# A change to a kernel

A Trainium2 kernel in raw Bass. Each change is traced through the code before it is run; then its result is given, and at the end why.

## The inputs

From the reference program:

~~~python
D_MODEL = 1024
BATCH = 1
SEQ = 512
DEPTH = 1
HEAD_DIM = 64
MIX_WIDTH = D_MODEL
ATTN_WIDTH = MIX_WIDTH // 2
ATTN_Q_HEADS = ATTN_WIDTH // HEAD_DIM
ATTN_KV_HEADS = 2
KV_WIDTH = ATTN_KV_HEADS * HEAD_DIM
WINDOW = 128
ATTN_BLOCK = 128
RWKV_WIDTH = MIX_WIDTH // 4
RWKV_HEADS = RWKV_WIDTH // HEAD_DIM
DECAY_LORA = 64
ICLR_LORA = 64
RWKV_LN_EPS = 64e-5
GLA_VAL_WIDTH = MIX_WIDTH // 4
GLA_HEADS = 4
GLA_VAL_DIM = GLA_VAL_WIDTH // GLA_HEADS
GLA_KEY_WIDTH = GLA_VAL_WIDTH // 2
GLA_KEY_DIM = GLA_KEY_WIDTH // GLA_HEADS
GLA_GATE_LORA = 16
GLA_GATE_NORMALIZER = 16.0
GLA_CHUNK = 64
IN_SPLITS = (ATTN_WIDTH, KV_WIDTH, KV_WIDTH, ATTN_WIDTH,
             3 * RWKV_WIDTH, RWKV_WIDTH,
             GLA_KEY_WIDTH, GLA_KEY_WIDTH, GLA_VAL_WIDTH, GLA_VAL_WIDTH)
IN_WIDTH = 2 * ATTN_WIDTH + 2 * KV_WIDTH + 4 * RWKV_WIDTH + 2 * GLA_KEY_WIDTH + 2 * GLA_VAL_WIDTH
NORM_EPS = 1e-6
DEPTH_2 = 2
N_META = 16
BLOCK_Q = 128
ROPE_THETA = 10000.0
RMS_EPS = 1e-6
def setup_inputs(seed=0):
    out = dict(first_inputs(seed))
    for name, value in second_inputs(seed + 1).items():
        if name != "x":
            out[name + "_2"] = value
    return out
def setup_inputs(seed=0):
    import zlib
    import numpy as np
    out = dict(_drawn_inputs(seed))
    spreads = {}
    factors = {'attn_sinks': 4.357,
     'rwkv_mu_w': 8.0,
     'rwkv_a0': 4.001,
     'rwkv_k_k': 5.165,
     'rwkv_k_a': 2.887,
     'rwkv_ln_w': 3.394,
     'rwkv_ln_b': 4.687,
     'gla_gk_b': 3.448,
     'gla_norm_w': 3.373,
     'da_lambda_q1_2': 8.0,
     'da_subln_2': 3.265,
     'dsa_norm_2': 4.327,
     'dsa_idx_k_norm_2': 5.623,
     'ffn_norm_2': 2.877,
     'ffn_conv_b_2': 2.923}
    for name, (base, spread) in spreads.items():
        noise = np.random.default_rng([zlib.crc32(name.encode()), seed]).standard_normal(out[name].shape)
        drawn = base * np.exp(spread * noise) if base else spread * noise
        out[name] = __import__('jax').numpy.asarray(drawn.astype(out[name].dtype))
    for name, factor in factors.items():
        out[name] = (out[name] * factor).astype(out[name].dtype)
    return out
~~~

## The kernel

This version passes the check below. Parts that the changes do not touch are left out, as marked.

~~~python
import math
from contextlib import ExitStack
import numpy as np
from concourse import mybir
P = 128
D = 1024
KT = D // P
T1 = 512
META = 16
T2 = T1 + META
HALF = T2 // 2
KEEP = META - 4
# ... lines 13 to 17 left out
RAW = 4
SPLIT = 2
# ... lines 20 to 36 left out
N_OUT = 8
N_DA = 24
# ... lines 39 to 45 left out
S_DA = S_OUT1 + N_OUT
# ... lines 47 to 54 left out
def build(nc, ins, out_t):
# ... lines 56 to 62 left out
    def sb(name, shape, dt=F32):
        return ctx.enter_context(nc.sbuf_tensor(name, shape, dt))
    def sem(name):
        return ctx.enter_context(nc.semaphore(name))
    class Steps:
        def __init__(self, eng, counter):
            self.eng, self.counter, self.n = eng, counter, 0
        def did(self, ins):
            ins.then_inc(self.counter, 1)
            self.n += 1
            return ins
        def settle(self):
            self.eng.wait_ge(self.counter, self.n)
        def link(self, ins):
            self.did(ins)
            self.settle()
# ... lines 79 to 82 left out
    ones = sb("ones", [P, P])
# ... lines 84 to 86 left out
    rs = sb("rs", [P, T2])
# ... lines 88 to 90 left out
    stat2 = sb("stat2", [P, 8])
# ... lines 92 to 100 left out
    hn_raw = first.enter_context(nc.sbuf_tensor("hn_raw", [P, KT * (T2 + 1)], F32))
    hn1 = hn_raw[:, 0:KT * T2].rearrange("p (k t) -> p k t", k=KT)
# ... lines 103 to 180 left out
    cr.at = max(cr.at, g_end)
# ... lines 182 to 205 left out
    rmask = first.enter_context(nc.sbuf_tensor("rmask", [P, 5 * 64], F32))
    lvlmask = first.enter_context(nc.sbuf_tensor("lvlmask", [P, 6, 64], F32))
    glamask = first.enter_context(nc.sbuf_tensor("glamask", [P, 7, T1 // 2], U8))
    diagmask = first.enter_context(nc.sbuf_tensor("diagmask", [P, P], U8))
    gblock = first.enter_context(nc.sbuf_tensor("gblock", [P, 256], F32))
    reset64 = first.enter_context(nc.sbuf_tensor("reset64", [P, T1], F32))
    reset128 = first.enter_context(nc.sbuf_tensor("reset128", [P, T1], F32))
    first.close()
    rounded = ExitStack()
    class Overlay:
        def __init__(self):
            self.at = 0
        def take(self, name, at, dims):
            if at > self.at:
                rounded.enter_context(nc.sbuf_tensor("ahead_of_" + name, [P, at - self.at], F32))
            self.at = at + int(np.prod(dims))
            return rounded.enter_context(nc.sbuf_tensor(name, [P, *dims], F32R))
# ... lines 223 to 228 left out
    rounded.close()
    ARENA2 = 29376
    raw = sb("raw", [P, RAW, KT * P])
    w_hi = sb("w_hi", [P, SPLIT, KT * P], F32R)
    w_lo = sb("w_lo", [P, SPLIT, KT * P], F32R)
    hn_hi = sb("hn_hi", [P, KT, T2], F32R)
    hn_lo = sb("hn_lo", [P, KT, T2], F32R)
    sq = sb("sq", [P, 2, T2])
    second = ExitStack()
    arena2 = second.enter_context(nc.sbuf_tensor("arena2", [P, ARENA2], F32))
    cb = Carve(arena2, ARENA2)
    cosT = cb.take(T2)
    sinT = cb.take(T2)
    kz = cb.take(8, T2)
# ... lines 243 to 248 stand in the diff
    prob_buf = cb.take(4, 2, T2)
    prob_flat = prob_buf.rearrange("p a b t -> p (a b) t")
    ki2 = prob_flat[:, 3, :]
    sel = prob_flat[:, 4:8, :]
    assert cb.at <= ARENA2 - 8 * 2 * T2 - 5 * 1024
    cb.at = ARENA2 - 8 * 2 * T2 - 5 * 1024
    vtok = cb.take(5, 1024)
    qz = cb.take(8, 2, T2)
# ... lines 257 to 273 left out
    second.close()
    heads_out = ExitStack()
    heads_out.enter_context(nc.sbuf_tensor("ahead_of_o_lo", [P, 2 * T2], F32))
    o_lo = heads_out.enter_context(nc.sbuf_tensor("o_lo", [P, KT, T2], F32R))
# ... lines 278 to 283 stand in the diff
    a_lo = third.enter_context(nc.sbuf_tensor("a_lo", [P, FT, T2], F32R))
    u_in = third.enter_context(nc.sbuf_tensor("u_in", [P, 4, T2 + 2], F32))
    u_c = third.enter_context(nc.sbuf_tensor("u_c", [P, 4, T2], F32))
    third.close()
# ... lines 288 to 296 left out
    raw_loaded = [sem(f"raw_loaded{r}") for r in range(RAW)]
    names = """once_dve once_pe once_act r_sums r_pointwise r_inputs r_norm_pe r_norm_dve r_norm_act slot_used params_in x_in consts_in meta_in out_stored dve_step act_step
        c_in c_silu x_in_2 cond_in ada_copied ada_cols lora_in gate_in gate_used norm_sq norm_sum norm_var norm_std hn_ready shift_diff lora_scaled
        lora_done in1_evac zeroed zero_cols
        s1_scores s1_soft s1_exp s1_prob s1_trans s1_pt s1_pv s1_out v1_trans v1_tok
        g_absz g_ln g_cum g_diff tables_in g_exp g_lvl g_score g_taken g_zero g_tr g_trc g_qk g_sc g_sd g_ops g_ost g_osq g_osum g_ovar g_ostd g_oinv g_orow g_done
                   r_prod r_masked r_tokps r_toksb
        r_n0 r_nready r_tps r_tsb r_xps x_upd r_wps r_wsb r_wtsb r_mps r_msb r_ups r_usb r_kps r_sps r_ssb r_dps r_dsb r_yps r_ysb
# ... lines 305 to 311 stand in the diff
    block = ctx.enter_context(nc.Block())
    def bank(b, n=T1):
        return psum[:, b, 0:n]
    def pair(g, parts=P):
# ... lines 316 to 324 left out
    def in_bank(item):
        return bank(item % 8 if item < ALONE else 4 + (item - ALONE) % 2)
# ... lines 327 to 343 left out
    def ring_hi(n):
        return ring_r[:, n % SPLIT, :]
    def ring_lo(n):
        return ring_r[:, SPLIT + n % SPLIT, :]
    MIX_ORDER = (0, 1, 2, 3, 6, 7, 4, 5)
    OUT_BANKS = (2, 6, 1, 5, 3, 7, 0, 4)
# ... lines 350 to 361 left out
    def y1(g):
        return y1_buf[:, g, :]
# ... lines 364 to 415 left out
    def hn_base(v):
        return KT * (v + 1)
    POOL_SLOTS = range(S_DSA + 3, S_DSAO + 2)
    def split_of(n):
        if n in POOL_SLOTS:
# ... lines 421 to 426 stand in the diff
        return prob1(0) if v == 2 else u_c[:, 0, :]
    def square(v, k):
        if k == 0:
            return square_sum(v)
        return prob1(1 + k % 2) if v == 2 else sq[:, k % 2, :]
    def tensor_block2(pe):
# ... lines 433 to 439 stand in the diff
        def both(g, w, x, j, k, first, last, parts=ALL):
            for a, (lo, hi) in enumerate(parts):
                o = psum[:, 2 * (g % 3) + a, 0:hi - lo]
                mm(o, w[0][:, j, :], x[0][:, k, lo:hi], start=first, stop=False)
                mm(o, w[0][:, j, :], x[1][:, k, lo:hi], start=False, stop=False)
                ins_ = mm(o, w[1][:, j, :], x[0][:, k, lo:hi], start=False, stop=last)
            return ins_
        def norm_sum(v, parts=ALL):
            pe.wait_ge(S["sq_used"], (KT - 1) * (v - 1))
            for a, (lo, hi) in enumerate(parts):
                last = mm(psum[:, 6 + a, 0:hi - lo], ones[:, :], square_sum(v)[:, lo:hi], start=True, stop=True)
            last.then_inc(S["norm_sum"], 1)
        def project(s0, groups, v, free, after=None, parts=ALL, between=None):
            for g in groups:
                w = slot(s0 + g)
                free(g)
                for k in range(KT):
                    if g == 0:
                        pe.wait_ge(S["hn_ready"], hn_base(v) + k + 1)
                    last = both(g, w, (hn_hi, hn_lo), k, k, k == 0, k == KT - 1, parts)
                    if k == KT - 1:
                        last.then_inc(S["slot_used"], 1)
                    if between:
                        between(g, k)
                if g == 0:
                    norm_sum(v, parts)
                if after:
                    after(g)
# ... lines 468 to 475 left out
        def dsa_attention():
            def scores(v):
# ... lines 478 to 480 left out
                if p is None:
                    for a in range(2):
                        for g in range(4):
                            last = mm(psum[32 * g:32 * g + 32, 2 * (v % 2) + a, 0:HALF], qlast[:, 4 * n + g, :],
# ... lines 485 to 599 left out
        def output_transposes(j):
            pe.wait_ge(S["hd_done"], j + 2)
            if j >= 2:
                pe.wait_ge(S["o_split"], j - 1)
# ... lines 604 to 608 left out
        def da_output():
# ... lines 610 to 617 left out
            for k in range(KT):
                pe.wait_ge(S["o_split"], k + 1)
                for g in range(2):
                    last = both(g, w[g], (o_hi, o_lo), k, k, k == 0, k == KT - 1)
                    if k == KT - 1:
                        last.then_inc(S["slot_used"], 1)
                if k + 2 < KT:
                    output_transposes(k + 2)
        def residual(s0, base, first_free, parts=ALL, first=0):
            for g in range(first, KT):
                w = slot(s0 + g)
# ... lines 629 to 632 left out
                for k in range(KT):
                    if g == 0:
                        pe.wait_ge(S["o_split"], base // 2 + k + 1)
                    last = both(g, w, (o_hi, o_lo), k, k, k == 0, k == KT - 1, parts)
                last.then_inc(S["slot_used"], 1)
        def residual_read(g, base):
            pe.wait_ge(S["res_done"], base + (7, 8, 6)[g])
        def ffn(i, v, s_up, s_down, base, up_parts=ALL, down_parts=ALL):
# ... lines 641 to 645 left out
            project(s_up, range(N_UP), v, free, parts=up_parts)
            n = s_down
            for g in range(KT):
# ... lines 649 to 652 left out
                for part in range(3):
                    w = slot(n)
                    for k in range(8 * part, min(8 * part + 8, FT)):
                        if g == 0:
                            pe.wait_ge(S["a_ready"], FT * i + k + 1)
                        last = both(g, w, (a_hi, a_lo), k % 8, k, k == 0, k == FT - 1, down_parts)
                    last.then_inc(S["slot_used"], 1)
                    n += 1
        pe.wait_ge(S["once_dve"], 1)
        mm(psum[:, 0, 0:2], ones[:, :], stat2[:, 0:2], start=True, stop=True).then_inc(S["once_pe"], 1)
        pe.wait_ge(S["once_act"], 1)
        def da_free(g):
            g -= 3
            if g < 0:
                return
            if g < 16:
                pe.wait_ge(S["rope_read"], g // 2 + 1)
            else:
                pe.wait_ge(S["v_ch"], g - 16 + 1)
# ... lines 672 to 678 stand in the diff
        pe.wait_ge(S["v_tok"], 8)
        pe.wait_ge(S["once_dve"], 2)
        da_attention()
        da_output()
        def da_o_free(g):
# ... lines 684 to 701 left out
        def index_key_sums():
            pe.wait_ge(S["once_act"], 2)
            pe.wait_ge(S["norm_var"], 5)
            for a in range(2):
                last = mm(psum[:, 6 + a, 0:HALF], ones[:, :], prob1(0)[:, a * HALF:(a + 1) * HALF], start=True, stop=True)
# ... lines 707 to 712 left out
        def index_scores(g, k):
# ... lines 714 to 723 left out
            for c in range(2):
                r = slice(64 * c, 64 * c + 64)
                last = mm(idx_bank(u, c), qi_sb[r, p, n * P:n * P + TILES[n][1]], ki2[r, META:keys(n)], start=True, stop=True)
# ... lines 727 to 734 left out
        project(S_DSA, range(N_DSA), 4, dsa_free, dsa_after, between=index_scores)
# ... lines 736 to 745 left out
        norm_sum(6, OUTPUT)
    def pool_block2(pool):
        g = nc.gpsimd
        def weight_rest(n):
            pool.wait_ge(S["w_hi_done"], n - S_SPLIT + 1)
            w = (n - S_DA) % SPLIT
            g.tensor_tensor(w_lo[:, w, :], raw[:, (n - S_DA) % RAW, :], w_hi[:, w, :].bitcast(F32), ALU.subtract).then_inc(S["w_split_p"], 1)
        def output_rests(base):
# ... lines 754 to 759 stand in the diff
        g.memset(qlast, 0.0).then_inc(S["zeroed"], 1)
        for n in POOL_SLOTS:
            weight_rest(n)
        output_rests(8)
    def weight_high(act, n):
        if n >= N_SLOTS:
            return
        if n < S_DA:
            act.wait_ge(S["slot_used"], n - SPLIT + 1 if n >= S_SPLIT + SPLIT else S_IN1)
            act.wait_ge(*ring_loaded(n))
            nc.scalar.activation(ring_hi(n), ring_slot(n), ACT.Copy).then_inc(S["w_hi_done"], 1)
            return
# ... lines 772 to 784 stand in the diff
            weight_high(act, n + SPLIT)
        def norm_tile(v, k, gain):
            t = tokens(v)
            if v < 6:
                A(hn_hi[:, k, t], h[:, k, t], ACT.Identity, scale=gain(k)).then_inc(S["x_hi"], 1)
            if k >= 3:
                act.wait_ge(S["sq_used"], (KT - 1) * (v - 2) + k - 2)
            A(square(v, k)[:, t], h[:, k, t], ACT.Square).then_inc(S["norm_sq"], 1)
        def norm_root(v):
            act.wait_ge(S["norm_var"], v + 1)
            A(rs[:, tokens(v)], rs[:, tokens(v)], ACT.Sqrt).then_inc(S["norm_std"], 1)
        def residual(v, s0, parts, base, gain=None):
            for g in range(KT):
                for part in range(parts):
                    ahead(s0 + parts * g + part)
                act.wait_ge(S["res_done"], base + g + 1)
                norm_tile(v, g, gain)
        def scatter(i, p, dst):
            act.wait_ge(S["rope_done"], i + 1)
            for r in range(4):
                m = 4 * p + r
                for half, src in enumerate((rope_t(i, 0), rope_t(i, 3))):
                    at = 64 * (m % 2) + 32 * half
                    act.dma_start(dst(m)[at:at + 32], src[32 * r:32 * r + 32, :]).then_inc(scattered[i % 2], 16)
        def to_tokens(j):
            act.wait_ge(S["v_tr"], 8 + j + 1)
            A(vtok[:, 0:4, j * P:(j + 1) * P], psum[:, 6, :].rearrange("p (n m) -> p n m", n=4), ACT.Copy)
            A(vtok[0:16, 4, j * P:(j + 1) * P], psum[0:16, 7, 0:P], ACT.Copy).then_inc(S["v_tok"], 1)
        def output_high(j, base, func=ACT.Copy, **kw):
            act.wait_ge(S["hd_tr"], base + j + 1)
            A(o_hi[:, j, 0:4 * P], turned(j), func, **kw).then_inc(S["o_hi"], 1)
        def last_high(layer, func=ACT.Copy, **kw):
            act.wait_ge(S["o_last_tr"], layer + 1)
            A(o_hi[:, :, 4 * P:T2], turned_last(), func, **kw).then_inc(S["o_last_hi"], 1)
        def da_attention():
# ... lines 820 to 840 left out
            def square(hd):
                item = DA_ITEMS.index(hd)
                act.wait_ge(S["a_o"], item + 1)
                if item:
                    act.wait_ge(S["hd_sum"], item)
                if hd is None:
                    A(osq[:, 4, :], otok[:, 4, 0:P], ACT.Square).then_inc(S["hd_sq"], 1)
                else:
                    A(osq[:, 0:4, :], otok[:, 0:4, hd * P:(hd + 1) * P], ACT.Square).then_inc(S["hd_sq"], 1)
            def root(batch, a, b):
                act.wait_ge(S["hd_var"], batch + 1)
                A(oroot[:, a:b], oroot[:, a:b], ACT.Sqrt).then_inc(S["hd_std"], 1)
# ... lines 853 to 871 left out
        def dsa_attention():
# ... lines 873 to 879 left out
            def copy(v):
# ... lines 881 to 884 left out
                if p is None:
                    A(pt2[:, v % 2, 0, :], psum[:, 4, :], ACT.Copy)
                    A(pt2[0:16, v % 2, 1, 0:P], psum[0:16, 5, 0:P], ACT.Copy).then_inc(S["a_pt"], 1)
                else:
                    A(pt2[:, v % 2, :, 0:keys(n)], psum[:, 4:6, 0:keys(n)], ACT.Copy).then_inc(S["a_pt"], 1)
            def high(first, end):
                for p in range(first, end):
                    act.wait_ge(S["a_o"], outputs_done(max(DSA_UNITS.index((p, 3)), LAST_AT[1])))
                    A(o_hi[:, p, :], oT[:, p, :], ACT.Copy).then_inc(S["o_hi"], 1)
# ... lines 894 to 903 left out
        def ffn(i, v, s_up):
            t = tokens(v + 1)
            def product_high(m):
                act.wait_ge(S["prod_done"], FT * i + m + 1)
                A(a_hi[:, m, t], u_c[:, (2 * m + 1) % 4, t], ACT.Copy).then_inc(S["a_hi_done"], 1)
            for g in range(N_UP):
                ahead(s_up + g)
# ... lines 911 to 919 left out
        for k in range(KT):
            act.wait_ge(S["x1_done"], k + 1)
            norm_tile(2, k, lambda k: col("da_norm", k))
        def to_plain_q(m):
            return qs[:, m // 2, :]
# ... lines 925 to 932 stand in the diff
            ahead(S_DA + 2 * i + 1)
        scatter(7, 3, to_k)
        for g in range(16, N_DA):
            ahead(S_DA + g)
        da_attention()
        residual(3, S_DAO, 1, 0, lambda k: col("ffn_norm", k))
        act.dma_start(cosT, ins["cosT"]).then_inc(S["rope_in"], 16)
        act.dma_start(sinT, ins["sinT"]).then_inc(S["rope_in"], 16)
        ffn(0, 3, S_UP0)
        residual(4, S_DOWN0, 3, 8, lambda k: col("dsa_norm", k))
        ahead(S_DSA)
        A(halves(prob1(0)), pair(0), ACT.Square).then_inc(S["once_act"], 1)
        norm_root(4)
        ahead(S_DSA + 1)
        act.wait_ge(S["once_dve"], 4)
        A(k_inv, k_inv, ACT.Sqrt).then_inc(S["once_act"], 1)
        for g in range(2, N_DSA):
            ahead(S_DSA + g)
# ... lines 951 to 968 left out
    def weight_low(ve, n):
        ve.wait_ge(S["w_hi_done"], n - S_SPLIT + 1)
        nc.vector.tensor_tensor(ring_lo(n), ring_slot(n), ring_hi(n).bitcast(F32), ALU.subtract).then_inc(S["w_split_d"], 1)
    def vector_block2(ve, st):
        V = nc.vector
        def weight_low(n):
# ... lines 975 to 989 stand in the diff
                V.tensor_tensor(square_sum(v)[:, t], square_sum(v)[:, t], square(v, k)[:, t], ALU.add).then_inc(S["sq_used"], 1)
        def norm_scale(v, between=None):
            ve.wait_ge(S["norm_sum"], v + 1)
            r = rs[:, tokens(v)]
            if v < 5:
                V.tensor_scalar(halves(r), psum[:, 6:8, 0:HALF], 1.0 / D, EPS, ALU.mult, ALU.add).then_inc(S["norm_var"], 1)
            elif v == 5:
                V.tensor_scalar(halves(r), psum[:, 6:8, 0:HALF_K], 1.0 / D, EPS, ALU.mult, ALU.add).then_inc(S["norm_var"], 1)
            else:
                V.tensor_scalar(r, psum[:, 6, 0:T1], 1.0 / D, EPS, ALU.mult, ALU.add).then_inc(S["norm_var"], 1)
            if between is not None:
                weight_low(between)
            ve.wait_ge(S["norm_std"], v + 1)
            st.link(V.reciprocal(r, r))
        def scale_tables():
            st.did(V.tensor_tensor(cosT, cosT, rs[:, :], ALU.mult))
            st.link(V.tensor_tensor(sinT, sinT, rs[:, :], ALU.mult))
        def tables_times(f):
            st.did(V.tensor_scalar(cosT, cosT, f, None, ALU.mult))
            st.link(V.tensor_scalar(sinT, sinT, f, None, ALU.mult))
        rs2 = halves(rs[:, :])
        cos2, sin2 = halves(cosT), halves(sinT)
        def rope(i, s0, g, lows=True):
            if lows and g:
                weight_low(s0 + g + 2)
            ve.wait_ge(S["slot_used"], s0 + g + 2)
# ... lines 1016 to 1022 left out
            if lows and g:
                weight_low(s0 + g + 3)
            ve.wait_ge(S["rope_read"], i + 1)
            V.tensor_tensor(rope_t(i, 0), rope_t(i, 0), rope_t(i, 1), ALU.subtract)
            V.tensor_tensor(rope_t(i, 3), rope_t(i, 3), rope_t(i, 2), ALU.add).then_inc(S["rope_done"], 1)
        def values(s0, g0, base, lows):
# ... lines 1029 to 1032 left out
            for j in range(8):
                ve.wait_ge(S["slot_used"], s0 + g0 + j + 1)
# ... lines 1035 to 1044 left out
        def output_low(j, base, gain=None):
            ve.wait_ge(S["o_hi"], base + j + 1)
            low_half(o_lo[:, j, 0:4 * P], turned(j), o_hi[:, j, 0:4 * P], gain).then_inc(S["o_split"], 1)
        def last_low(layer, gain=None):
            ve.wait_ge(S["o_last_hi"], layer + 1)
            low_half(o_lo[:, :, 4 * P:T2], turned_last(), o_hi[:, :, 4 * P:T2], gain).then_inc(S["o_last"], 1)
# ... lines 1051 to 1189 left out
        def residual(v, s0, parts, base, gain=None):
            for g in range(KT):
                for part in range(parts):
                    n = s0 + parts * g + part
                    if part < parts - 1:
                        weight_low(n + 2)
                ve.wait_ge(S["slot_used"], n + 1)
# ... lines 1197 to 1203 left out
                weight_low(n + 2)
                norm_tile(v, g, gain)
        def ffn(i, v, s_up, s_down, base, gain=None):
            if i == 0:
                st.link(V.memset(u_in[:, :, 0:2], 0.0))
            norm_scale(v, s_up + 2)
            t = tokens(v + 1)
            taps = [slice(t.start + j, T2 + j) for j in range(3)]
            def product_rest(m):
                ve.wait_ge(S["a_hi_done"], FT * i + m + 1)
                V.tensor_tensor(a_lo[:, m, t], u_c[:, (2 * m + 1) % 4, t], a_hi[:, m, t].bitcast(F32), ALU.subtract).then_inc(S["a_ready"], 1)
            for g in range(N_UP):
                n = N_UP * i + g
                ve.wait_ge(S["slot_used"], s_up + g + 1)
                if i == 0:
                    V.tensor_tensor(halves(u_in[:, g % 4, 2:T2 + 2]), pair(g), rs2, ALU.mult).then_inc(S["u_evac"], 1)
                else:
                    V.tensor_tensor(halves(u_in[:, g % 4, KEEP + 2:T2 + 2]), kept_pair(g), halves(rs[:, KEEP:T2]), ALU.mult).then_inc(S["u_evac"], 1)
                if g == 0:
                    weight_low(s_up + 3)
                elif g > 1:
                    weight_low(s_up + g + 2)
# ... lines 1226 to 1232 left out
                if g % 2:
                    ve.wait_ge(S["silu_done"], (n + 1) // 2)
                    ve.wait_ge(S["conv_done"], n + 1)
                    V.tensor_tensor(c, u_c[:, (g - 1) % 4, t], c, ALU.mult).then_inc(S["prod_done"], 1)
                elif g:
# ... lines 1238 to 1246 stand in the diff
        scaled = st.n
        for g in range(KT + 2):
            if g < KT:
                st.did(V.scalar_tensor_tensor(out=y1(g), in0=y1(g), scalar=small[:, 16 + g:17 + g], in1=rs[:, 0:T1], op0=ALU.mult, op1=ALU.mult))
# ... lines 1251 to 1269 stand in the diff
        residual(3, S_DAO, 1, 0, lambda k: col("ffn_norm", k))
        ffn(0, 3, S_UP0, S_DOWN0, 8, lambda k: col("dsa_norm", k))
        norm_scale(4, S_DSA + 2)
        ve.wait_ge(S["rope_in"], 64)
        ve.wait_ge(S["slot_used"], S_DSA + 2)
        V.tensor_scalar(halves(k_own), pair(0), col("idx_norm", 0), None, ALU.mult)
        V.tensor_scalar(halves(k_other), pair(1), col("idx_norm", 1), col("half_sign"), ALU.mult, ALU.mult).then_inc(S["once_dve"], 1)
        st.link(V.tensor_tensor(k_rs, rs[:, :], rs[:, :], ALU.mult))
        ve.wait_ge(S["once_pe"], 2)
        st.link(V.scalar_tensor_tensor(out=halves(k_inv), in0=psum[:, 6:8, 0:HALF], scalar=1.0 / P, in1=halves(k_rs), op0=ALU.mult, op1=ALU.mult))
        V.tensor_scalar(k_inv, k_inv, EPS, None, ALU.add).then_inc(S["once_dve"], 1)
        scale_tables()
        ve.wait_ge(S["slot_used"], S_DSA + G_WI + 1)
# ... lines 1283 to 1286 left out
        st.did(V.tensor_tensor(k_rs, cosT, k_inv, ALU.mult))
        st.link(V.tensor_tensor(k_inv, sinT, k_inv, ALU.mult))
        st.did(V.tensor_tensor(k_own, k_own, k_rs, ALU.mult))
# ... lines 1290 to 1298 left out
        def index_sums(u):
# ... lines 1300 to 1310 left out
            if p == 3:
                d = sel[0:w, n - 1, n * P:n * P + w]
                st.did(V.tensor_tensor(d, d, causalf[0:w, 0:w], ALU.add))
# ... lines 1314 to 1346 left out
        for j in range(8):
            ve.wait_ge(S["slot_used"], S_DSA + G_V + j + 1)
# ... lines 1349 to 1356 left out
        for k in range(KT):
            V.scalar_tensor_tensor(out=h[:, k, META:T2], in0=h[:, k, META:T2], scalar=col("final_norm", k), in1=rs[:, META:T2], op0=ALU.mult, op1=ALU.mult).then_inc(S["final_done"], 1)
    @block.sync
    def _(sp):
# ... lines 1361 to 1367 left out
        def refill(n):
            if n < S_IN1 + RING1:
                sp.wait_ge(S["slot_used"], n - RING + 1)
            elif n < S_SPLIT + RING1:
                sp.wait_ge(S["slot_used"], n - RING1 + 1)
# ... lines 1373 to 1391 left out
        for n in range(S_IN1 + 10, S_DA):
# ... lines 1393 to 1399 left out
        def dsa_scatter(i):
            sp.wait_ge(S["rope_done"], i + 1)
            for r in range(4):
                m = 4 * ((i - 8) % 2 if i < 10 else (i - 10) % 4) + r
                dst = (qi_sb if i < 10 else qs if i < 14 else kz)[:, m // 2, :]
                for half, src in enumerate((rope_t(i, 0), rope_t(i, 3))):
                    at = 64 * (m % 2) + 32 * half
                    sp.dma_start(dst[at:at + 32], src[32 * r:32 * r + 32, :]).then_inc(scattered[i % 2], 16)
        sp.wait_ge(S["hn_ready"], 3 * KT)
        for r in range(RAW):
            sp.dma_start(raw[:, r, :], ins["weights"][S_DA + r]).then_inc(raw_loaded[r], 16)
        for j in range(RAW, N_SLOTS - S_DA):
            sp.wait_ge(*split_of(S_DA + j - RAW))
            sp.dma_start(raw[:, j % RAW, :], ins["weights"][S_DA + j]).then_inc(raw_loaded[j % RAW], 16)
            if S_DA + j in SCATTER_AFTER:
                dsa_scatter(SCATTER_AFTER[S_DA + j])
        for k in range(0, KT, 2):
            sp.wait_ge(S["final_done"], k + 2)
# ... lines 1418 to 1420 left out
    def _(pe):
        mm = nc.tensor.matmul
        def slot(n):
            pe.wait_ge(*ring_loaded(n))
            return ring_slot(n).rearrange("p (k m) -> p k m", k=KT)
        def split_slot(n):
            pe.wait_ge(*split_of(n))
            return [w(n).rearrange("p (k m) -> p k m", k=KT) for w in (ring_hi, ring_lo)]
        def three(out, w, k, x_hi, x_lo, start, stop):
# ... lines 1430 to 1442 stand in the diff
                last = mm(psum[:, (6, 7, 3, 2)[q], j:j + 1], ada_row[:, q, j * P:(j + 1) * P], ones[:, 0:1], start=True, stop=True)
            last.then_inc(S["ada_cols"], 1)
        pe.wait_ge(S["c_silu"], 1)
        for q in range(4):
            for m in range(4 * q, 4 * q + 4):
                pe.wait_ge(w_loaded[m % RING], 16 * (m // RING + 1))
            for k in range(KT):
                r = slice(32 * (k % 4), 32 * (k % 4) + 32)
                at = 4 * (q % 2)
                last = mm(psum[r, 2 + q, :], c_pad[:, k, :], ring[:, at:at + 4, k * P:(k + 1) * P], start=k < 4, stop=k >= 4)
            last.then_inc(S["slot_used"], 4)
# ... lines 1454 to 1463 left out
        def in1(item, g, between=None):
            w = split_slot(S_IN1 + g)
            free_bank(item)
            for k in range(KT):
                if g == 1:
                    pe.wait_ge(S["hn_ready"], KT + k + 1)
                last = three(in_bank(item), w, k, h1_hi(k), h1_lo(k), k == 0, k == KT - 1)
                if k == KT - 1:
                    last.then_inc(S["slot_used"], 1)
                if between:
                    between(k)
        w = slot(S_IN1)
        for k in range(KT):
            pe.wait_ge(S["hn_ready"], k + 1)
            last = mm(bank(0), w[:, k, :], h1[:, k, 1:T1 + 1], start=k == 0, stop=False)
        last.then_inc(S["slot_used"], 1)
        pe.wait_ge(S["shift_diff"], KT)
        pe.wait_ge(S["lora_scaled"], KT)
        for k in range(KT):
            last = mm(bank(0), loraW[:, k, :], zb_d(k), start=False, stop=k == KT - 1)
# ... lines 1484 to 1488 left out
        for j in range(5):
            free_bank(8 + j)
            mm(bank((8 + j) % 8), lora2[:, j, :], (low if j < 4 else glow), start=True, stop=True).then_inc(S["lora_done"], 1)
# ... lines 1492 to 1501 left out
        def s1_scores(u):
            n, g = units[u]
            lo = max(0, n - 1) * P
# ... lines 1505 to 1544 left out
        for g in range(12, N_IN1):
            def between(k, at=8 * (g - 12)):
# ... lines 1547 to 1606 left out
        for c, at in enumerate(G_STATE_AT):
# ... lines 1608 to 1647 left out
        for j in range(2):
            pe.wait_ge(S["g_oinv"], j + 1)
            spread_columns(bank(6 + j), g_cols[:, 8 * j:8 * j + 8]).then_inc(S["g_orow"], 1)
# ... lines 1651 to 1656 left out
        def turn(k):
# ... lines 1658 to 1661 left out
            for m in (2 * TURNS[k], 2 * TURNS[k] + 1):
                at = 64 * (m % 8)
# ... lines 1664 to 1756 left out
        for i in range(2):
            pe.wait_ge(S["r_ysb"], i + 1)
            mm(r_bank(i, 1), bones, sg[:, i, :], start=True, stop=True).then_inc(S["r_norm_pe"], 1)
# ... lines 1760 to 1764 left out
            spread_columns(r_bank(i, 0), r_cols[:, 16 + 8 * i:24 + 8 * i]).then_inc(S["r_norm_pe"], 1)
        for g in range(N_OUT):
            w = split_slot(S_OUT1 + g)
            for j, k in enumerate(MIX_ORDER):
                if g == 0:
# ... lines 1770 to 1777 stand in the diff
        g = nc.gpsimd
        g.memset(zb[:, :, 0:1], 0.0).then_inc(S["zeroed"], 1)
        def g_distance(lv):
            n = T1 // (2 << lv)
            e, b = g_e(lv), g_b.rearrange("p (n w) -> p n w", w=2 << lv)
            edge = b[:, :, (1 << lv) - 1:1 << lv].to_broadcast([P, n, 1 << lv])
            g.tensor_tensor(g_half(e, lv, 1), b[:, :, 1 << lv:2 << lv], edge, ALU.subtract)
            g.tensor_tensor(g_half(e, lv, 0), edge, b[:, :, 0:1 << lv], ALU.subtract).then_inc(S["g_diff"], 1)
# ... lines 1786 to 1789 left out
        pool.wait_ge(S["slot_used"], S_IN1 + N_IN1)
# ... lines 1791 to 1809 left out
    def _(act):
        A = nc.scalar.activation
        st = Steps(act, S["act_step"])
# ... lines 1813 to 1815 left out
        for k in range(KT):
            if k % 4 == 0:
                act.wait_ge(S["x_in_2" if k else "x_in"], 16)
            A(hn1[:, k, 0:T1], h[:, k, META:T2], ACT.Square).then_inc(S["norm_sq"], 1)
        act.wait_ge(S["norm_var"], 1)
        A(rs[:, 0:T1], rs[:, 0:T1], ACT.Sqrt).then_inc(S["norm_std"], 1)
        for q in range(4):
            act.wait_ge(S["slot_used"], 4 * q + 4)
            A(ada_row[:, q, :], psum[:, 2 + q, :], ACT.Copy).then_inc(S["ada_copied"], 1)
        for k in range(KT):
            act.wait_ge(S["hn_ready"], k + 1)
            A(h1_hi(k), h1[:, k, 1:T1 + 1], ACT.Copy).then_inc(S["x_hi"], 1)
        weight_high(act, S_SPLIT)
        weight_high(act, S_SPLIT + 1)
        def take(item):
            if item < 8 and item != 0:
                act.wait_ge(S["slot_used"], S_IN1 + item + 1)
# ... lines 1833 to 1836 left out
            else:
                act.wait_ge(S["slot_used"], S_IN1 + item - 5 + 1)
# ... lines 1839 to 1841 left out
        def ahead(g):
            act.wait_ge(S["slot_used"], S_IN1 + g + 1)
            weight_high(act, S_IN1 + g + SPLIT)
# ... lines 1845 to 1878 left out
        A(v1tok, psum[:, 7, 0:512].rearrange("p (a b) -> p a b", a=4), ACT.Copy).then_inc(S["v1_tok"], 1)
# ... lines 1880 to 1888 left out
        def s1_copy(u):
# ... lines 1890 to 1894 left out
            A(pt1[:, u % 2, 0:w], psum[:, 6, 0:w], ACT.Copy).then_inc(S["s1_pt"], 1)
# ... lines 1896 to 1924 left out
        for j in range(2):
            act.wait_ge(S["g_tr"], j + 1)
            A(g_vt[:, :, j * P:(j + 1) * P], psum[:, 4 + j, 0:512].rearrange("p (c m) -> p c m", c=4), ACT.Copy).then_inc(S["g_trc"], 1)
        act.wait_ge(S["g_tr"], 3)
        A(g_kt[:, 0:3, :], psum[:, 6, 0:384].rearrange("p (c m) -> p c m", c=3), ACT.Copy).then_inc(S["g_trc"], 1)
# ... lines 1930 to 1941 left out
        A(r_cols[:, 0:16], psum[:, 2, 0:16], ACT.Sqrt).then_inc(S["r_pointwise"], 1)
# ... lines 1943 to 1945 left out
        for j in range(2):
            act.wait_ge(S["g_ovar"], j + 1)
            A(g_cols[:, 8 * j:8 * j + 8], g_cols[:, 8 * j:8 * j + 8], ACT.Sqrt).then_inc(S["g_ostd"], 1)
        def r_tokens(k):
            act.wait_ge(S["r_tokps"], k + 1)
            m = 2 * TURNS[k]
            A(r_tok[:, m:m + 2, :, :], psum[:, 4 * (k % 2) + 3, :].rearrange("p (u q m) -> p u q m", u=2, q=4), ACT.Copy).then_inc(S["r_toksb"], 1)
        def r_copy(dst, i, b, **kw):
            return A(items(dst, i), r_bank(i, b).rearrange("p (u m) -> p u m", u=8), ACT.Copy, **kw)
# ... lines 1955 to 1969 left out
        def out_high(k):
            A(mix_hi(k), mix[:, k, :], ACT.Copy).then_inc(S["x_hi"], 1)
        for i in range(2):
            act.wait_ge(S["r_yps"], i + 1)
            A(sg[:, i, :], r_bank(i, 2), ACT.Copy).then_inc(S["r_ysb"], 1)
# ... lines 1975 to 1982 left out
        for i in range(2):
            act.wait_ge(S["r_norm_dve"], i + 3)
            A(r_cols[:, 16 + 8 * i:24 + 8 * i], r_cols[:, 16 + 8 * i:24 + 8 * i], ACT.Sqrt).then_inc(S["r_norm_act"], 1)
# ... lines 1986 to 1988 left out
        for i in range(2):
            act.wait_ge(S["r_done"], i + 1)
            out_high(4 + i)
        for g in range(N_OUT):
# ... lines 1993 to 2001 stand in the diff
        act_block2(act)
    @block.vector
    def _(ve):
        V = nc.vector
        st = Steps(ve, S["dve_step"])
        V.memset(ones[:, :], 1.0).then_inc(S["zero_cols"], 1)
        V.memset(c_pad, 0.0).then_inc(S["zero_cols"], 1)
        ve.wait_ge(S["norm_sum"], 1)
        V.tensor_scalar(rs[:, 0:T1], bank(1), 1.0 / D, 1e-6, ALU.mult, ALU.add).then_inc(S["norm_var"], 1)
        ve.wait_ge(S["norm_std"], 1)
        V.memset(h1[:, :, 0:1], 0.0)
        st.link(V.reciprocal(rs[:, 0:T1], rs[:, 0:T1]))
        for k in range(KT):
            st.did(V.tensor_tensor(h1[:, k, 1:T1 + 1], h[:, k, META:T2], rs[:, 0:T1], ALU.mult))
        st.settle()
        ve.wait_ge(S["params_in"], 16)
        for q in range(4):
# ... lines 2019 to 2022 left out
            for j in range(2):
                V.tensor_scalar(h1[:, k + j, 1:T1 + 1], h1[:, k + j, 1:T1 + 1], small[:, 8 + k + j:9 + k + j], ada[:, 4 * q + j:4 * q + j + 1],
                                ALU.mult, ALU.add).then_inc(S["hn_ready"], 1)
            if q:
                ve.wait_ge(S["hn_ready"], k)
                for j in (k - 2, k - 1):
                    V.tensor_tensor(zb_d(j), h1[:, j, 0:T1], h1[:, j, 1:T1 + 1], ALU.subtract).then_inc(S["shift_diff"], 1)
        ve.wait_ge(S["hn_ready"], KT)
        for k in range(KT - 2, KT):
            V.tensor_tensor(zb_d(k), h1[:, k, 0:T1], h1[:, k, 1:T1 + 1], ALU.subtract).then_inc(S["shift_diff"], 1)
# ... lines 2033 to 2036 left out
        weight_low(ve, S_SPLIT)
        ve.wait_ge(S["slot_used"], S_SPLIT)
        ve.wait_ge(S["shift_diff"], KT)
        for k in range(KT):
            ve.wait_ge(S["x_hi"], k + 1)
            V.tensor_tensor(h1_lo(k), h1[:, k, 1:T1 + 1], h1_hi(k).bitcast(F32), ALU.subtract).then_inc(S["hn_ready"], 1)
        weight_low(ve, S_SPLIT + 1)
        ve.wait_ge(S["zeroed"], 1)
        def token_mix(j):
            ve.wait_ge(S["in1_evac"], ALONE + 1 + j)
            st.link(V.tensor_tensor(dmix, zb[:, j, 0:T1], zb[:, j, 1:T1 + 1], ALU.subtract))
# ... lines 2048 to 2059 left out
        V.scalar_tensor_tensor(out=norm_tmp[:, 0:T1], in0=gz, scalar=-1.0, in1=gz, op0=ALU.mult, op1=ALU.min).then_inc(S["g_absz"], 1)
        weight_low(ve, S_IN1 + 8 + SPLIT)
        ve.wait_ge(S["g_ln"], 1)
        st.link(V.scalar_tensor_tensor(out=gz, in0=gz, scalar=0.0, in1=norm_tmp[:, 0:T1], op0=ALU.min, op1=ALU.subtract))
# ... lines 2064 to 2120 left out
        V.tensor_tensor(g_d[:, 1, :].rearrange("p (n w) -> p n w", w=P), b128[:, :, P - 1:P].to_broadcast([P, 4, P]), b128, ALU.subtract).then_inc(S["g_cum"], 1)
# ... lines 2122 to 2125 left out
        def g_take(lv):
            if lv == 0:
                ve.wait_ge(S["g_zero"], 1)
            for hd in range(0, 4, 2):
# ... lines 2130 to 2133 left out
                if lv < 7:
                    at = g_at[:, hd:hd + 2, :].rearrange("p h (n a w) -> p h n a w", a=2, w=1 << lv)[:, :, :, 1, :]
# ... lines 2136 to 2182 left out
        V.tensor_tensor(r_dec, r_b, r_dec, ALU.subtract).then_inc(S["r_inputs"], 1)
# ... lines 2184 to 2274 left out
        def out_low(j):
            k = MIX_ORDER[j]
            ve.wait_ge(S["x_hi"], KT + j + 1)
            V.tensor_tensor(mix_lo(k), mix[:, k, :], mix_hi(k).bitcast(F32), ALU.subtract).then_inc(S["hn_ready"], 1)
# ... lines 2279 to 2292 left out
        out_low(5)
        for i in range(2):
            ve.wait_ge(S["r_norm_pe"], i + 5)
            st.link(V.scalar_tensor_tensor(out=r_kk[:, i, :], in0=sg[:, i, :], scalar=col("ln_w", i), in1=r_bank(i, 0), op0=ALU.mult, op1=ALU.mult))
            st.link(V.scalar_tensor_tensor(out=r_kk[:, i, :], in0=r_kk[:, i, :], scalar=col("ln_b", i), in1=mix[:, 4 + i, :], op0=ALU.add, op1=ALU.add))
# ... lines 2298 to 2305 stand in the diff
        ve.wait_ge(S["gate_used"], N_GATE)
# ... lines 2307 to 2312 stand in the diff
    k, m = w.shape
    return w.reshape(k // P, P, m // P, P).transpose(2, 1, 0, 3).reshape(m // P, P, k)
def _down(w):
    g = _groups(w)
# ... lines 2317 to 2332 left out
    cut = np.cumsum([512, 128, 128, 512, 768, 256, 128, 128, 256, 256])
# ... lines 2334 to 2398 left out
def _constants():
# ... lines 2400 to 2425 left out
    return {
# ... lines 2427 to 2431 left out
        "cosT": np.tile(np.cos(ang).T, (4, 1)).astype(f32), "sinT": np.tile(np.sin(ang).T, (4, 1)).astype(f32),
    }
def kernel(**inputs):
# ... lines 2435 to 2438 left out
    ins = {k[3:]: nc.dram_tensor(k, v.shape, mybir.dt.from_np(v.dtype), kind="ExternalInput").ap() for k, v in arrays.items()}
# ... lines 2440 to 2444 left out
~~~

## The check

Each version is built for the chip and then run in the instruction-level simulator with its race detector on. The run must end, and the outputs must be finite and agree with the reference within bounds. A version can fail by a data race, a semaphore race, a deadlock, NaN or inf, wrong values, a read of memory that it has not written, or a refusal by the build. The simulator fills memory that was never written with NaN and refuses most reads of bytes that still belong to an earlier tile.

## Change 1, to the kernel above

~~~diff
--- before.py
+++ after.py
@@ -243,6 +243,7 @@
     rope_at = cb.at
     rope_buf = cb.take(2, 4, T2)
     oT = rope_buf.rearrange("p a b t -> p (a b) t")
+    vch_at = cb.at
     vch = cb.take(2, T2)
     wch = vch[:, 0, :]
     pt = cb.take(2, 4 * P)
@@ -278,6 +279,10 @@
     heads_out.enter_context(nc.sbuf_tensor("ahead_of_o_hi", [P, ARENA2 - 8 * 2 * T2 - 10 * T2], F32))
     o_hi = heads_out.enter_context(nc.sbuf_tensor("o_hi", [P, KT, T2], F32R))
     heads_out.close()
+    early = ExitStack()
+    early.enter_context(nc.sbuf_tensor("ahead_of_w_third", [P, vch_at], F32))
+    w_third = early.enter_context(nc.sbuf_tensor("w_third", [P, 2, KT * P], F32R))
+    early.close()
     third = ExitStack()
     third.enter_context(nc.sbuf_tensor("tables_again", [P, 2 * T2], F32))
     a_hi = third.enter_context(nc.sbuf_tensor("a_hi", [P, FT, T2], F32R))
@@ -305,7 +310,7 @@
                 r_done x1_done
             rope_in rope_read rope_done v_ch v_tr v_tok a_sc a_max a_exp a_prob a_tr a_pt a_pv a_o
             hd_sq hd_sum hd_var hd_std hd_tr o_last_tr o_last_hi o_last hd_done res_done u_evac conv_done silu_done a_ready
-            w_hi_done w_split_d w_split_p sq_used x_hi o_hi o_split prod_done a_hi_done final_done
+            w_hi_done w_split_d w_split_p sq_used x_hi o_hi o_split prod_done a_hi_done final_done y_sum
                     i_sc i_relu i_acc sel_done sel_spread q_last""".split()
     scattered = [sem(f"scattered{i}") for i in range(2)]
     S = {n: sem(n) for n in names}
@@ -421,6 +426,10 @@
             return S["w_split_p"], n - POOL_SLOTS.start + 1
         earlier = n - S_SPLIT + 1
         return S["w_split_d"], earlier if n < POOL_SLOTS.start else earlier - len(POOL_SLOTS)
+    def split_at(n):
+        if n == S_DA + 2:
+            return w_third[:, 0, :], w_third[:, 1, :]
+        return w_hi[:, (n - S_DA) % SPLIT, :], w_lo[:, (n - S_DA) % SPLIT, :]
     def tokens(v):
         return slice((0, KEEP, META)[max(0, v - 4)], T2)
     def square_sum(v):
@@ -433,7 +442,7 @@
         mm = nc.tensor.matmul
         def slot(n):
             pe.wait_ge(*split_of(n))
-            return [w[:, (n - S_DA) % SPLIT, :].rearrange("p (k m) -> p k m", k=KT) for w in (w_hi, w_lo)]
+            return [w.rearrange("p (k m) -> p k m", k=KT) for w in split_at(n)]
         ALL = ((0, HALF), (HALF, T2))
         KEPT = ((KEEP, KEEP + HALF_K), (KEEP + HALF_K, T2))
         OUTPUT = ((META, T2),)
@@ -672,7 +681,17 @@
         def da_after(g):
             if g > 16:
                 v_transpose(g - 17, 0)
-        project(S_DA, range(N_DA), 2, da_free, da_after)
+        first_two = [slot(S_DA), slot(S_DA + 1)]
+        for k in range(KT):
+            pe.wait_ge(S["hn_ready"], hn_base(2) + k + 1)
+            for g in range(2):
+                last = both(g, first_two[g], (hn_hi, hn_lo), k, k, k == 0, k == KT - 1)
+                if k == KT - 1:
+                    last.then_inc(S["slot_used"], 1)
+        def da_norm(g, k):
+            if g == 2 and k == 0:
+                norm_sum(2)
+        project(S_DA, range(2, N_DA), 2, da_free, da_after, between=da_norm)
         v_transpose(7, 0)
         for b in range(2):
             pe.wait_ge(scattered[b], 128 * 4)
@@ -754,6 +773,11 @@
             for k in range(KT):
                 pool.wait_ge(S["o_hi"], base + k + 1)
                 g.tensor_tensor(o_lo[:, k, :], oT[:, k, :], o_hi[:, k, :].bitcast(F32), ALU.subtract).then_inc(S["o_split"], 1)
+        for k in range(1, KT - 1):
+            pool.wait_ge(S["norm_sq"], KT * 2 + k + 1)
+            if k > 1:
+                pool.wait_ge(S["sq_used"], k - 1)
+            g.tensor_tensor(square_sum(2), square_sum(2), square(2, k), ALU.add).then_inc(S["sq_used"], 1)
         pool.wait_ge(S["norm_var"], 3)
         g.memset(da_qlast, 0.0).then_inc(S["zeroed"], 1)
         pool.wait_ge(S["norm_var"], 5)
@@ -772,13 +796,14 @@
         act.wait_ge(S["slot_used"], max(S_DA, n - SPLIT + 1))
         j = n - S_DA
         act.wait_ge(raw_loaded[j % RAW], 16 * (j // RAW + 1))
-        nc.scalar.activation(w_hi[:, j % SPLIT, :], raw[:, j % RAW, :], ACT.Copy).then_inc(S["w_hi_done"], 1)
+        nc.scalar.activation(split_at(n)[0], raw[:, j % RAW, :], ACT.Copy).then_inc(S["w_hi_done"], 1)
     def act_block2(act):
         A = nc.scalar.activation
         st = Steps(act, S["act_step"])
         st.n = 1
         act.wait_ge(S["once_pe"], 1)
         A(stat2[:, 2:4], psum[:, 0, 0:2], ACT.Exp).then_inc(S["once_act"], 1)
+        A(stat2[:, 6:7], ones[:, 0:1], ACT.Sqrt)
         act.dma_start(cosT, ins["cosT"]).then_inc(S["rope_in"], 16)
         act.dma_start(sinT, ins["sinT"]).then_inc(S["rope_in"], 16)
         def ahead(n):
@@ -925,8 +950,9 @@
         def to_k(m):
             return kz[:, m // 2, :]
         for i in range(8):
-            ahead(S_DA + 2 * i)
-            if i == 0:
+            if i:
+                ahead(S_DA + 2 * i)
+            else:
                 norm_root(2)
             if i:
                 scatter(i - 1, (i - 1) % 4, to_plain_q if i <= 4 else to_k)
@@ -975,15 +1001,15 @@
             if n >= N_SLOTS:
                 return
             ve.wait_ge(S["w_hi_done"], n - S_SPLIT + 1)
-            w = (n - S_DA) % SPLIT
-            V.tensor_tensor(w_lo[:, w, :], raw[:, (n - S_DA) % RAW, :], w_hi[:, w, :].bitcast(F32), ALU.subtract).then_inc(S["w_split_d"], 1)
+            hi, lo = split_at(n)
+            V.tensor_tensor(lo, raw[:, (n - S_DA) % RAW, :], hi.bitcast(F32), ALU.subtract).then_inc(S["w_split_d"], 1)
         def norm_tile(v, k, gain):
             t = tokens(v)
             if v < 6:
                 ve.wait_ge(S["x_hi"], KT * v + k + 1)
                 V.scalar_tensor_tensor(out=hn_lo[:, k, t], in0=h[:, k, t], scalar=gain(k), in1=hn_hi[:, k, t].bitcast(F32),
                                        op0=ALU.mult, op1=ALU.subtract).then_inc(S["hn_ready"], 1)
-            if k:
+            if k and (v > 2 or k == KT - 1):
                 ve.wait_ge(S["norm_sq"], KT * v + k + 1)
                 if k > 1:
                     ve.wait_ge(S["sq_used"], (KT - 1) * (v - 2) + k - 1)
@@ -1238,9 +1264,9 @@
                     product_rest(g // 2 - 1)
             product_rest(FT - 1)
             residual(v + 1, s_down, 3, base, gain)
+        weight_low(S_DA)
         ve.wait_ge(S["norm_sum"], 2)
         V.tensor_scalar(rs[:, 0:T1], bank(1), 1.0 / D, 1e-6, ALU.mult, ALU.add).then_inc(S["norm_var"], 1)
-        weight_low(S_DA)
         weight_low(S_DA + 1)
         ve.wait_ge(S["norm_std"], 2)
         st.link(V.reciprocal(rs[:, 0:T1], rs[:, 0:T1]))
@@ -1251,19 +1277,21 @@
             if 0 < g <= KT:
                 ve.wait_ge(S["dve_step"], scaled + g)
                 V.tensor_tensor(h[:, g - 1, META:T2], h[:, g - 1, META:T2], y1(g - 1), ALU.add).then_inc(S["x1_done"], 1)
+            if g == 6:
+                weight_low(S_DA + 2)
             if g > 1:
                 norm_tile(2, g - 2, lambda k: col("da_norm", k))
         ve.wait_ge(S["once_act"], 1)
         st.link(V.tensor_tensor(stat2[:, 4:5], stat2[:, 3:4], stat2[:, 2:3], ALU.subtract))
         st.did(V.tensor_scalar(stat2[:, 4:5], stat2[:, 4:5], -LAMBDA_INIT, None, ALU.add))
         st.link(V.tensor_scalar(stat2[:, 5:6], col("subln"), 1.0 - LAMBDA_INIT, None, ALU.mult))
-        norm_scale(2, S_DA + 2)
+        norm_scale(2, S_DA + 3)
         ve.wait_ge(S["rope_in"], 32)
-        scale_tables()
-        weight_low(S_DA + 3)
+        st.did(V.scalar_tensor_tensor(out=cosT, in0=cosT, scalar=-0.125, in1=rs[:, :], op0=ALU.mult, op1=ALU.mult))
+        st.link(V.scalar_tensor_tensor(out=sinT, in0=sinT, scalar=-0.125, in1=rs[:, :], op0=ALU.mult, op1=ALU.mult))
         for i in range(8):
-            if i in (0, 4):
-                tables_times(-0.125 if i == 0 else -8.0)
+            if i == 4:
+                tables_times(-8.0)
             rope(i, S_DA, 2 * i)
         values(S_DA, 16, 0, True)
         da_attention()
@@ -1430,13 +1458,13 @@
             mm(out, w[0][:, k, :], x_hi, start=start, stop=False)
             mm(out, w[0][:, k, :], x_lo, start=False, stop=False)
             return mm(out, w[1][:, k, :], x_hi, start=False, stop=stop)
-        def norm_sums1(v):
+        def norm_sums1():
             for k in range(KT):
-                pe.wait_ge(S["norm_sq"], KT * v + k + 1)
+                pe.wait_ge(S["norm_sq"], k + 1)
                 last = mm(bank(1), ones[:, :], hn1[:, k, 0:T1], start=k == 0, stop=k == KT - 1)
             last.then_inc(S["norm_sum"], 1)
         pe.wait_ge(S["zero_cols"], 1)
-        norm_sums1(0)
+        norm_sums1()
         def ada_columns(q):
             pe.wait_ge(S["ada_copied"], q + 1)
             for j in range(4):
@@ -1770,8 +1798,8 @@
                     pe.wait_ge(S["hn_ready"], 2 * KT + j + 1)
                 last = three(bank(OUT_BANKS[g]), w, k, mix_hi(k), mix_lo(k), j == 0, j == KT - 1)
             last.then_inc(S["slot_used"], 1)
-        pe.wait_ge(S["norm_sq"], KT + 3)
-        norm_sums1(1)
+        pe.wait_ge(S["y_sum"], KT - 1)
+        mm(bank(1), ones[:, :], hn1[:, 0, 0:T1], start=True, stop=True).then_inc(S["norm_sum"], 1)
         tensor_block2(pe)
     @block.gpsimd
     def _(pool):
@@ -1993,9 +2021,11 @@
             act.wait_ge(S["slot_used"], S_OUT1 + g + 1)
             if g + SPLIT < N_OUT:
                 weight_high(act, S_OUT1 + g + SPLIT)
-            A(y1(g), bank(OUT_BANKS[g]), ACT.Copy)
+            if g < N_OUT - 1:
+                A(y1(g), bank(OUT_BANKS[g]), ACT.Copy)
             A(hn1[:, g, 0:T1], bank(OUT_BANKS[g]), ACT.Square).then_inc(S["norm_sq"], 1)
-        for n in range(S_DA, S_DA + SPLIT):
+        A(y1(N_OUT - 1), bank(OUT_BANKS[N_OUT - 1]), ACT.Copy)
+        for n in range(S_DA, S_DA + SPLIT + 1):
             weight_high(act, n)
         act.wait_ge(S["norm_var"], 2)
         A(rs[:, 0:T1], rs[:, 0:T1], ACT.Sqrt).then_inc(S["norm_std"], 1)
@@ -2298,8 +2328,16 @@
             V.tensor_tensor(mix[:, 4 + i, :], r_kk[:, i, :], rgate[:, i, :], ALU.mult).then_inc(S["r_done"], 1)
         out_low(6)
         out_low(7)
+        def add_squares(g):
+            ve.wait_ge(S["norm_sq"], KT + g + 1)
+            if g > 1:
+                ve.wait_ge(S["y_sum"], g - 1)
+            V.tensor_tensor(hn1[:, 0, 0:T1], hn1[:, 0, 0:T1], hn1[:, g, 0:T1], ALU.add).then_inc(S["y_sum"], 1)
         for g in range(N_OUT - SPLIT):
+            if g > 1:
+                add_squares(g - 1)
             weight_low(ve, S_OUT1 + g + SPLIT)
+        add_squares(N_OUT - SPLIT - 1)
         V.tensor_copy(identb[:, :], ident[:, :])
         V.tensor_scalar(causalb[:, :], causalf[:, :], -1.0, None, ALU.mult)
         V.tensor_copy(eye16b[0:16, :].rearrange("p (a m) -> p a m", a=8), ident[0:16, 0:16].rearrange("p (a m) -> p a m", a=1).to_broadcast([16, 8, 16]))
@@ -2307,6 +2345,8 @@
         st.link(V.tensor_tensor(ada[:, 16:24], ada[:, 16:24], col("ada_b", 16, 8), ALU.add))
         st.link(V.tensor_tensor(small[:, 16:24], ada[:, 16:24], col("norm_post", 0, 8), ALU.mult))
         V.tensor_tensor(stat2[:, 0:2], col("lam_q", 0, 2), col("lam_k", 0, 2), ALU.mult).then_inc(S["once_dve"], 1)
+        for g in range(N_OUT - SPLIT, N_OUT):
+            add_squares(g)
         vector_block2(ve, st)
     ctx.close()
 def _groups(w):
~~~

### Trace

1. The hunks, in order.
   - `vch_at = cb.at` records where `vch` starts.
   - `w_third` [P, 2, 1024] F32R is laid over arena2 from `vch_at`.
   - Semaphore `y_sum` is new.
   - `split_at(n)` sends slot S_DA+2 to `w_third` and all others to `w_hi`/`w_lo`; `slot` uses it.
   - PE runs S_DA and S_DA+1 interleaved over k, with `norm_sum(2)` moved to g == 2, k == 0.
   - Pool takes square additions k = 1..6 of v = 2 and increments `sq_used`.
   - `weight_high` writes `split_at(n)[0]`; a Sqrt on `ones[:, 0:1]` goes to `stat2[:, 6:7]`; `ahead(S_DA)` is dropped at i = 0.
   - DVE `weight_low` uses `split_at`, and `norm_tile` keeps only k = 7 for v = 2.
   - `weight_low(S_DA)` moves earlier, `weight_low(S_DA + 2)` goes at g == 6, `norm_scale(2, S_DA + 3)` replaces the S_DA+2 form, and the tables fold in -0.125.
   - `norm_sums1` becomes v = 0 only; the second sum is one matmul of `hn1[:, 0]` after `y_sum` reaches 7.
   - ACT skips and then appends the last `y1` copy, and its loop now covers S_DA, S_DA+1 and S_DA+2.
   - DVE gains `add_squares`, called for 1..7.

2. Does the `w_third` placement build? It needs 2 x 1024 words from `vch_at`, inside an arena of 29376 words. After `vch` come `pt` and `prob_buf` (8 x 528 words), and the kernel asserts `cb.at` lies below the `vtok` start. The span of 2048 words is less than 2 x 528 + 1024 + 4224, so it stays inside. The stack is closed, so no net space is added.

3. Do the `y_sum` counts fit? The DVE loop runs g = 0..5. At g = 2 it calls add_squares(1), waiting `norm_sq` >= 8+2 = 10, and at g = 5 it calls add_squares(4), waiting for 13. Then come add_squares(5), (6) and (7). That makes 7 increments, and PE waits for KT-1 = 7. Call g = 2 waits `y_sum` >= 1 and call 7 waits >= 6, so each in-place add of `hn1[:, 0]` follows the last, by semaphore.

4. Can `add_squares` starve the weight split? At g = 5, DVE waits for ACT's square of group 4, which needs slot S_OUT1+4 finished. Its low half was made at loop trip g = 2, before this wait. ACT trip 4 also runs weight_high(S_OUT1+6), which needs slot_used S_OUT1+5, already covered by the same trip's first wait. At g = 2, the wait is for group 1, whose low half comes from earlier code. No cycle.

5. Does bank 1 clash? `OUT_BANKS[2]` is 1, and ACT reads it for `y1(2)` and its square before `norm_sq` 11. PE's matmul waits for `y_sum` 7, which implies `norm_sq` 16, so those reads are over. The late `y1(7)` copy reads bank 4, while PE's next writes are to banks 1 and 0.

6. Now ACT's loop `for n in range(S_DA, S_DA + SPLIT + 1): weight_high(act, n)`, whose wait is `act.wait_ge(S["slot_used"], max(S_DA, n - SPLIT + 1))`, left unchanged by the diff.
   - n = S_DA gives max(S_DA, S_DA-1) = S_DA.
   - n = S_DA+1 gives S_DA.
   - n = S_DA+2 gives max(S_DA, S_DA+1) = S_DA+1.

   The last belongs to a weight that once shared a buffer with slot S_DA. The buffer moved, but the wait stayed.

7. What is `slot_used` at that point? The output projection increments once for each of 8 groups, and ACT itself waits `S_OUT1 + g + 1` for g = 7, which is S_OUT1+8 = S_DA. So the count stands at S_DA when that projection ends. The next increment is in the new PE block: `last.then_inc(S["slot_used"], 1)` at k == KT-1 for g = 0.

8. Can PE reach that increment? It first passes `pe.wait_ge(S["hn_ready"], hn_base(2) + k + 1)`. `hn_base(2)` is 8 x 3 = 24, so k = 0 needs 25. Printed increments before block 2 are 8 (h1), 8 (h1_lo) and 8 (mix_lo), that is 24. The 25th is from DVE `norm_tile(2, 0)`.

9. Can DVE reach `norm_tile(2, 0)`? It runs weight_low(S_DA), needing w_hi_done of S_DA, which ACT has given. It then waits `norm_sum` >= 2, given by PE's single matmul, then weight_low(S_DA + 1), also available. Then comes `ve.wait_ge(S["norm_std"], 2)`. That increment is ACT's Sqrt on `rs[:, 0:T1]`, which stands after the loop of step 6. ACT's queue is in order, so it is never issued. Even past it, `norm_tile` needs `x_hi` 17, also from ACT's later `norm_tile(2, k)`.

10. Could another increment supply S_DA+1? Printed increments of `slot_used` are PE's only, in program order. In tensor_block2 the first is at step 7's place, behind the `hn_ready` 25 wait. PE also waits there for `once_act` 1, which ACT increments in act_block2, after the same blocked wait. So PE stops even earlier, at `pe.wait_ge(S["once_act"], 1)`. The cycle closes: ACT waits for `slot_used` S_DA+1 from PE, and PE waits for `once_act` from ACT.

11. Remaining places, briefly. Pool gives `sq_used` 1..6, and DVE waits for 6 before giving the 7th, so that count is sound; Pool stops on `norm_sq` 18, which sits in blocked ACT code. The folded table scale -0.125 equals the former two multiplications. `w_third` could overlie live first-phase buffers, whose addresses are partly left out, but neither half is written before the block: ACT's write stands behind the unmet wait and DVE's needs `w_hi_done` from it.

12. Weighing: the counts in steps 3, 4 and 11 hold, and the bank check closes. The unmet wait in step 6 holds on every schedule and comes before any use of `w_third` or the reshaped projection. The Trainium skill lists an unsatisfiable set of semaphore waits as a usual cause of a kernel hang. The forecast is that ACT, PE, DVE and Pool all stop with `slot_used` at S_DA.

Verdict before the run: it deadlocks (chance of passing: 3 in 100).

### Result

The version deadlocked.

~~~text
DeadlockException: Deadlock detected!
simulate(): machine quiescent with 18 timeline(s) still parked — deadlock:
  core 0 I-14386: parked on SemWait { wait: SyncWait { sync_type: semaphore, id: 140, ant_name: Some("norm_sq"), wait_mode: sem_ge_imm, wait_value: Some(18), wait_reg: None }, receive_overhead_ns: 35 }
  core 0 I-14972: parked on SemWait { wait: SyncWait { sync_type: semaphore, id: 123, ant_name: Some("slot_used"), wait_mode: sem_ge_imm, wait_value: Some(51), wait_reg: None }, receive_overhead_ns: 4 }
  core 0 I-17487: parked on SemWait { wait: SyncWait { sync_type: semaphore, id: 143, ant_name: Some("norm_std"), wait_mode: sem_ge_imm, wait_value: Some(2), wait_reg: None }, receive_overhead_ns: 7 }
[cut]
~~~

## Trying a fix

Step 6 found this fault. The message's `slot_used` at 51 is ACT's wait for S_DA+1; `norm_std` at 2 is the DVE of step 9, and `norm_sq` at 18 is the Pool of step 11. A repair must release only S_DA+2 at S_DA, since slots S_DA+3 onward still reuse `w_hi`.

~~~diff
--- before.py
+++ after.py
@@ -794,5 +794,5 @@
             nc.scalar.activation(ring_hi(n), ring_slot(n), ACT.Copy).then_inc(S["w_hi_done"], 1)
             return
-        act.wait_ge(S["slot_used"], max(S_DA, n - SPLIT + 1))
+        act.wait_ge(S["slot_used"], S_DA if n == S_DA + 2 else max(S_DA, n - SPLIT + 1))
         j = n - S_DA
         act.wait_ge(raw_loaded[j % RAW], 16 * (j // RAW + 1))
~~~

With S_DA as the count, the output projection alone satisfies ACT, which then reaches its Sqrt and `once_act`. Slot S_DA+3 still waits for S_DA+2, the last reader of its buffer. `w_third` takes 2048 words, inside the 2080 of `vch` and `pt`, so the running squares in the probability buffer likely stay clear. The new risk is a first-phase buffer, placed in left-out lines, still live under `w_third` or under the earlier `w_lo` write. A pass is more likely than not. Chance of passing: 77 in 100.

The patched version passed the check.

The pass confirms that the wait for S_DA+1 was the only fault the check could reach; the patched version was not run on a chip. The patch cures it. It gives up no overlap and no part of the change, and the printed lines show no second place to mend. In the try, S_DA+2 is the count that slot S_DA+3 waits for; the last reader of its buffer is slot S_DA+1, whose end brings `slot_used` to that count. The try's remark on first-phase buffers rested on left-out lines. This run raised no race there, but no hunk was tested alone.

## Why change 1 failed

The rule comes from the code and from ACT's strict FIFO queue in the Trainium skill: a wait cannot precede, on its own queue, the work that its increment depends on. Before the change the loop stopped at S_DA+1, whose wait was S_DA; S_DA+2 was left to `ahead(S_DA)`, after `once_act` and the Sqrt. The skill page on hangs names unsatisfiable semaphore waits as a cause, so a chip would hang too (not run).

The trace in hindsight. The forecast was right, by the true cause. Step 6 decided it, and steps 7 to 10 closed the cycle. Step 8 says PE "first passes" the `hn_ready` wait; in fact `once_act` 1 and the two `slot` waits come earlier, as step 10 corrects for `once_act`. Step 4 rests on left-out code for the low half of S_OUT1+1, and step 8's 24 partly on left-out loop lines. Step 11 left open whether `w_third` overlies live first-phase buffers, and the failing run does not settle that.

To carry over. When a load is moved to a third buffer and issued earlier on an in-order queue, recompute its reuse wait, and check that the awaited increment does not depend on work later on that same queue.
